# A change to a kernel

A Trainium2 kernel in raw Bass. Each change is traced through the code before it is run; then its result is given, and at the end why.

## The inputs

From the reference program:

~~~python
D_MODEL = 1024
BATCH = 1
SEQ = 128
DEPTH = 2
DEC_BATCH = 1
DEC_SEQ = 512
PAST_LEN = 256
GRID_W = 64
HEAD_DIM = 64
W_A = D_MODEL // 4
W_B = D_MODEL // 2
W_C = D_MODEL - W_A - W_B
H_A = W_A // HEAD_DIM
HD_A = HEAD_DIM
RWKV_DECAY_LORA = 64
RWKV_ICLR_LORA = 64
RWKV_GATE_LORA = 128
DECAY_SCALE = 0.606531
H_B = W_B // HEAD_DIM
DV = HEAD_DIM
DK = HEAD_DIM // 2
ROPE_PAIRS = DK // 4
ROPE_BASE = 10000.0
Q_BLOCK = 128
LRU_BW = HEAD_DIM
LRU_BLOCKS = W_C // LRU_BW
CONV_W = 4
CONV_LEFT = 2
LRU_C = 8.0
PEER_HEADS = 8
PEER_N_KEYS = 128
PEER_TOPK = 16
PEER_DQ = 256
N_EXPERTS = PEER_N_KEYS ** 2
PEER_BLOCK = 128
D_IN = 3 * W_A + 3 * W_B + 2 * W_C
SPLIT_POINTS = (W_A, 2 * W_A, 3 * W_A, 3 * W_A + W_B, 3 * W_A + 2 * W_B, 3 * W_A + 3 * W_B, 3 * W_A + 3 * W_B + W_C)
RMS_EPS = 1e-6
GN_EPS = 64e-5
kernel_name = 'hybrid_diffusion_rwkv7_diffattn_rglru_peer_step'
~~~

The reference program's inputs, by name, type and shape:

~~~text
x_prompt: float32 [1, 128, 1024]
x_sample: float32 [1, 512, 1024]
c: float32 [1, 1024]
cache_k: float32 [1, 2, 8, 256, 64]
cache_v: float32 [1, 2, 8, 256, 64]
state_rwkv: float32 [1, 2, 2, 4, 64, 64]
state_lru: float32 [1, 2, 2, 256]
c_ctx: float32 [1024]
mod_w: float32 [2, 1024, 6144]
mod_b: float32 [2, 6144]
norm1_g: float32 [2, 1024]
norm2_g: float32 [2, 1024]
w_in: float32 [2, 1024, 2816]
w_out: float32 [2, 1024, 1024]
rwkv_w0: float32 [2, 2, 256]
rwkv_wA: float32 [2, 2, 1024, 64]
rwkv_wB: float32 [2, 2, 64, 256]
rwkv_a0: float32 [2, 2, 256]
rwkv_aA: float32 [2, 2, 1024, 64]
rwkv_aB: float32 [2, 2, 64, 256]
rwkv_gA: float32 [2, 1024, 128]
rwkv_gB: float32 [2, 128, 256]
rwkv_kk: float32 [2, 256]
rwkv_ka: float32 [2, 256]
rwkv_rk: float32 [2, 4, 64]
rwkv_ln_g: float32 [2, 256]
diff_lq1: float32 [2, 32]
diff_lk1: float32 [2, 32]
diff_lq2: float32 [2, 32]
diff_lk2: float32 [2, 32]
diff_subln_g: float32 [2, 64]
lru_conv_w: float32 [2, 4, 256]
lru_conv_b: float32 [2, 256]
lru_wa: float32 [2, 2, 4, 64, 64]
lru_ba: float32 [2, 2, 256]
lru_wx: float32 [2, 2, 4, 64, 64]
lru_bx: float32 [2, 2, 256]
lru_lambda: float32 [2, 2, 256]
peer_wq: float32 [2, 1024, 2048]
peer_keys: float32 [2, 8, 2, 128, 128]
peer_u: float32 [2, 16384, 1024]
peer_v: float32 [2, 16384, 1024]
final_norm_g: float32 [1024]
~~~

## The kernel

This version passes the check below. Parts that the changes do not touch are left out, as marked.

~~~python
import itertools
from contextlib import ExitStack
import numpy as np
import concourse.bass as bass
from concourse import mybir
F32 = mybir.dt.float32
U32 = mybir.dt.uint32
F32R = mybir.dt.float32r
BF16 = mybir.dt.bfloat16
ALU = mybir.AluOpType
ACT = mybir.ActivationFunctionType
AX = mybir.AxisListType
P = 128
D = 1024
DEPTH = 2
NS = 512
NPR = 128
NT = NS + NPR
TILES = NT // P
PAST = 256
GRID_W = 64
KC = D // P
HD = 64
CA = 2
HA = 4
# ... lines 26 to 30 left out
CH = 64
PH = 8
TOPK = 16
NKEY = 128
# ... lines 35 to 43 left out
CI = {}
# ... lines 45 to 50 left out
VI = {}
# ... lines 52 to 96 left out
    def sb(self, st, name, shape, dt=F32):
        self.n += 1
        return st.enter_context(self.nc.sbuf_tensor(f"{name}_{self.n}", shape, dt))
class LayerVectors:
    def __init__(self, g, l):
# ... lines 102 to 104 left out
        def v(name, a=0, b=None):
            at, w = VI[name]
# ... lines 107 to 115 left out
    def products(self, ve):
        g, c = self.g, self.c
        lq = self.v("lq").rearrange("p (a k) -> p a k", a=4)
        for i in range(2):
            c.then(ve.tensor_tensor(g.tiny[:, 8:8 + DK], lq[:, 2 * i, :], lq[:, 2 * i + 1, :], ALU.mult))
            c.then(ve.tensor_reduce(g.tiny[:, i:i + 1], g.tiny[:, 8:8 + DK], AX.X, ALU.add))
# ... lines 122 to 149 left out
def gemm(g, name, weights, n_out, R, SR, rhs, take, source, prefetch=None):
# ... lines 151 to 153 left out
    with ExitStack() as st, nc.Block() as block:
        before = source(st)
        raw = g.sb(st, f"{name}_raw", [P, R, KC, P])
        hi = g.sb(st, f"{name}_hi", [P, SR, KC, P], F32R)
        lo = g.sb(st, f"{name}_lo", [P, SR, KC, P], F32R)
# ... lines 159 to 213 left out
        def _(ve):
# ... lines 215 to 220 left out
            def turn(i, last):
                for j in range(R):
                    ve.wait_ge(ready, i * R + (j + 1 + SR))
                    take(ve, i * R + j, g.ps[:, 2 * j:2 * j + 2, 0:H2]).then_inc(taken, 1)
                    if not (last and j + SR >= R):
                        low(i, j + SR)
# ... lines 227 to 239 left out
class Modulation:
    def __init__(self, g, st, weights, out, n, ring, name="mod"):
        self.g, self.weights, self.out, self.n = g, weights, out, n
        self.R = ring
        self.ring = g.sb(st, "mod_ring", [P, ring, MC, MP])
        self.rows = g.sb(st, "mod_rows", [P, 2, MP])
        self.w_in = [g.sem(f"{name}_w_loaded{i}") for i in range(ring)]
        self.used, self.row, self.turned, self.taken = (
            g.sem(f"{name}_{x}") for x in ("halves_used", "row_taken", "transposed", "columns_taken"))
# ... lines 249 to 258 left out
        for half in range(2):
# ... lines 260 to 265 left out
    def turn(self, pe, i):
        pe.wait_ge(self.row, i + 1)
        if i >= 1:
            pe.wait_ge(self.taken, i)
        for c in range(MP // P):
            mm = pe.matmul(self.g.ps[:, 7, 2 * c:2 * c + 2], self.rows[:, i % 2, c * P:(c + 1) * P], self.g.groups[:, :],
                           start=True, stop=True)
        mm.then_inc(self.turned, 1)
# ... lines 274 to 323 left out
    v, ve = g.v, c.eng
# ... lines 325 to 329 left out
def norm_programs(g, st, name, out, gain, shift, squares, low=None, kept=None, roots=None, chunks=None):
# ... lines 331 to 337 left out
        for kc in range(KC):
# ... lines 339 to 344 left out
        for kc in range(KC):
# ... lines 346 to 354 left out
        for kc in range(KC):
# ... lines 356 to 367 left out
        for kc in range(KC):
# ... lines 369 to 377 left out
def split_programs(g, name, src, hi, lo):
# ... lines 379 to 381 left out
        for kc in chunks:
            nc.scalar.activation(hi[:, kc, :], src[:, kc, :], ACT.Copy).then_inc(high, 1)
    def lows(ve, chunks):
        for kc in chunks:
            ve.wait_ge(high, kc + 1)
            ve.tensor_tensor(lo[:, kc, :], src[:, kc, :], hi[:, kc, :].bitcast(F32), ALU.subtract).then_inc(low, 1)
    first, rest = range(KC // 2), range(KC // 2, KC)
# ... lines 389 to 393 left out
VP = 2 * P
# ... lines 395 to 406 left out
        self.last = g.sb(st, "last", [P, 2, CC])
# ... lines 408 to 438 left out
        for u, first in enumerate(self.GATE_COLUMN):
# ... lines 440 to 457 left out
        for u, first in enumerate(self.GATE_COLUMN):
# ... lines 459 to 464 left out
        for u, first in enumerate(self.GATE_COLUMN):
# ... lines 466 to 481 left out
        before = [x for x in range(4) if self.GATE_COLUMN[x] + 1 <= self.GATE_COLUMN[u] + (2 if root else 1)]
# ... lines 483 to 489 left out
        for u, first in enumerate(self.GATE_COLUMN):
# ... lines 491 to 512 left out
        for u, first in enumerate(self.GATE_COLUMN):
# ... lines 514 to 521 left out
def proj_stage(g, l, lora):
# ... lines 523 to 527 left out
    loaded, rot, cosd, sind, added = (g.sem(f"rope_{x}") for x in ("consts_loaded", "rotated", "cos_done", "sin_done", "added"))
    key_squared, key_summed, key_taken, key_logs, key_roots, lora_in = (
        g.sem(x) for x in ("key_squared", "key_summed", "key_sums_taken", "key_logs", "key_roots", "lora_in"))
    with ExitStack() as st, nc.Block() as block:
# ... lines 532 to 536 left out
        hi = g.sb(st, "proj_hi", [P, W, KC, P], F32R)
        lo = g.sb(st, "proj_lo", [P, W, KC, P], F32R)
# ... lines 539 to 545 left out
        def weights(n):
# ... lines 547 to 549 left out
            at = i * VP + value_slots(i)[0].index(n % W) * P
# ... lines 551 to 567 left out
        def _(sync):
            vectors.load(sync)
            for n in range(NW):
# ... lines 571 to 573 left out
                if n == W - 1:
                    lru.load(sync)
                    at = CI["cos"][0]
# ... lines 577 to 615 left out
        def _(pe):
# ... lines 617 to 656 left out
            for i in range(NV):
                pe.wait_ge(w_lo, NPROJ + 2 * i + 2)
                at = value_slots(i)[1]
# ... lines 660 to 718 left out
def head_sums(g, pe, src, ready, done, n_chunks=CA, first_bank=0):
# ... lines 720 to 881 left out
    return sum(key_halves(i) for i in range(u)) + half + 1
# ... lines 883 to 887 left out
def mix_stage(g, l, keep):
# ... lines 889 to 891 left out
    loaded, zeroed, stored, own, final = (g.sem(f"scan_{x}") for x in ("loaded", "zeroed", "stored", "steps", "final_states"))
    state_in = g.sem("scan_state_loaded")
    bt_ready, bt_taken, tok_ready, tok_taken = (
# ... lines 895 to 899 left out
    A, B, C, W, S = 0, 1, 2, 3, 4
    OUT = CA * P
    with ExitStack() as st, nc.Block() as block:
# ... lines 903 to 923 left out
        def half(i, dr):
# ... lines 925 to 952 left out
        def _(pe):
# ... lines 954 to 972 left out
            def hop(name, step, added):
                ts = [tile(step, dr) for dr in range(2)]
                if name == "pairs":
                    for dr in range(2):
                        for c in range(CA):
                            for f in blocks:
                                for h in range(2):
                                    rows, at = slice(h * HD, (h + 1) * HD), (2 * dr + c) * 2 * CH
# ... lines 981 to 983 left out
                elif name == "lower":
                    for dr in range(2):
                        for c in range(CA):
                            for f in blocks:
                                for h in range(2):
                                    rows, at = slice(h * HD, (h + 1) * HD), (2 * dr + c) * CH
# ... lines 990 to 994 left out
                elif name.startswith("square") or name == "inverse":
# ... lines 996 to 1014 left out
                    if name in XWITH:
                        for u in range(2 * HA):
                            for f in blocks:
                                at = u % HA * 2 * CH
# ... lines 1019 to 1027 left out
                    if name == "inverse":
                        for dr, c, h, rows in units:
                            col = c * P + h * HD
                            for i, f in enumerate(blocks):
                                at = half(i, dr) * CA * P + col
                                mm = pe.matmul(g.ps[f, B, at:at + HD], mk[f, dr, c, h, 0, :], g.vtok[f, ts[dr], col:col + HD], start=True, stop=True)
                        mm.then_inc(tok_ready, 1)
                else:
# ... lines 1036 to 1042 left out
                    elif name.startswith("sa"):
                        for c in range(CA):
                            for h in range(2):
                                at = c * P + h * HD
# ... lines 1047 to 1050 left out
                    else:
                        for c in range(CA):
# ... lines 1053 to 1056 left out
                            for j in range(2):
                                for h in range(2):
                                    for dr in range(2):
                                        rows, at = slice(h * HD, (h + 1) * HD), c * P + h * HD
# ... lines 1061 to 1088 left out
            def turn(u, k):
                pe.wait_ge(comb, u + 1)
                if half_count(u, k) >= 2:
                    pe.wait_ge(pt_ready, half_count(u, k) - 1)
                if u >= 2:
                    pe.wait_ge(o_taken, u // 2)
                keys = half_keys(u, k)
                for j in range((keys.stop - keys.start) // P):
                    at = keys.start + j * P
                    mm = pe.transpose(g.ps[:, W, j * P:(j + 1) * P], pd[:, u % 2, at:at + P], g.ident)
                mm.then_inc(t_ready, 1)
# ... lines 1100 to 1195 left out
        def _(ve):
# ... lines 1197 to 1201 left out
            def take(step, name, sums):
# ... lines 1203 to 1222 left out
                elif name in XWITH:
                    ve.wait_ge(xready, sums)
                    ve.tensor_copy(pw.rearrange("p (d h) n -> p d h n", d=2), pair_sums[:, :, :, 0, :]).then_inc(byv, 1)
                    last = ve.tensor_tensor(x.rearrange("p (d h) n -> p d h n", d=2), x.rearrange("p (d h) n -> p d h n", d=2),
# ... lines 1227 to 1231 left out
                elif name == "inverse":
                    last = ve.tensor_tensor(x, x, by_unit(C), ALU.add)
                else:
                    i = int(name[-1])
                    if name.startswith("rhs"):
                        ve.wait_ge(tok_taken, step + 1)
                        last = ve.tensor_tensor(rh[:, :], tv[:, i, :], g.ps[:, A, 0:CA * P], ALU.add)
                    elif name.startswith("sa"):
                        last = ve.tensor_copy(sa[:, :], g.ps[:, B, 0:CA * P])
                    else:
                        o.then(ve.tensor_tensor(szt[:, :, :, :].rearrange("p d c n -> p d (c n)"), sz[:, :, :, :].rearrange("p d c n -> p d (c n)"),
                                                g.ps[:, B:C + 1, 0:CA * P], ALU.add))
                        for dr in range(2):
                            ch = 2 * ts[dr] + half(i, dr)
                            for c in range(CA):
                                last = ve.scalar_tensor_tensor(sz[:, dr, c, :], szt[:, dr, c, :], pc[:, dr, c, ch:ch + 1],
# ... lines 1248 to 1250 left out
                        if i == 1:
                            for dr in range(2):
                                out = g.outT[:, 0:CA, ts[dr] * P:(ts[dr] + 1) * P]
                                o.wait()
                                last = ve.tensor_tensor(out, out, half_bank((A, B)[dr], 1), ALU.add)
# ... lines 1256 to 1303 left out
def mix_finish(g, l, keep):
# ... lines 1305 to 1309 left out
    with ExitStack() as st, nc.Block() as block:
# ... lines 1311 to 1313 left out
        flat = lambda n: g.flat[:, 1024 * (n % 2):1024 * (n % 2) + NT]
# ... lines 1315 to 1351 left out
        def _(ve):
# ... lines 1353 to 1359 left out
            for c in range(CB + CA):
                ve.wait_ge(sums, SQUARES + c + 1)
                ve.tensor_scalar(s[:, c, :], flat(SQUARES + c), 1.0 / HD, SUB_EPS if c < CB else GN_EPS, ALU.mult, ALU.add).then_inc(taken, 1)
            for c in range(CA):
                ve.wait_ge(sums, BONUS + c + 1)
                ve.tensor_tensor(bo[:, c, :], flat(BONUS + c), g.proj[:, V0 + c, :], ALU.mult).then_inc(taken, 1)
# ... lines 1366 to 1381 left out
def residual_take(g, part):
    def take(ve, oc, sums):
        for a, b in ((0, H2), (H2, NS), (NS, NT)):
            c, h = int(a >= NS), a // H2
# ... lines 1386 to 1389 left out
    return take
AHEAD = 64
IN_SELECT = 52
# ... lines 1393 to 1399 stand in the diff
        self.u = g.sb(st, "u", [P, U_RING, KC, P])
        self.hh = g.sb(st, "hh", [P, 2, ND])
        self.u_in = [g.sem(f"u_loaded{i}") for i in range(U_RING)]
        self.spilled = [g.sem(f"hidden_stored{i}") for i in range(2)]
        self.h_ready, self.h_taken = (g.sem(f"exp_{x}") for x in ("h_ready", "h_taken"))
    def load(self, sync, n, slot, first=False):
        if not first:
            sync.wait_ge(self.h_ready, n - U_RING + 1)
        sync.dma_start(self.u[:, slot, :, :], self.g.dram["peer_u"][self.l, n]).then_inc(self.u_in[slot], 16)
    def products(self, pe, slot, bank, chunks):
        for kc in chunks:
            mm = pe.matmul(self.g.ps[:, bank, 0:ND], self.u[:, slot, kc, :], self.x[:, kc, 0:ND], start=(kc == 0), stop=(kc == KC - 1))
        return mm
    def hidden(self, pe, n, times, first=False):
        pe.wait_ge(self.u_in[n % U_RING], times * 16)
        if not first:
            pe.wait_ge(self.h_taken, n - 1)
        self.products(pe, n % U_RING, n % 2, range(KC)).then_inc(self.h_ready, 1)
    def gelu(self, act, n, slot):
        act.wait_ge(self.h_ready, n + 1)
        return self.g.nc.scalar.activation(self.hh[:, slot, :], self.g.ps[:, slot, 0:ND], ACT.Gelu)
    def gelu_to_spill(self, act, n, slot, times, first=False):
        if not first:
            act.wait_ge(self.spilled[slot], times * 16)
        self.gelu(act, n, slot).then_inc(self.h_taken, 1)
    def spill(self, sync, n, slot):
        sync.wait_ge(self.h_taken, n + 1)
        sync.dma_start(self.g.dram["hidden"][:, bass.ds(n, 1), :], self.hh[:, slot, :].unsqueeze(1)).then_inc(self.spilled[slot], 16)
class Gathered:
    def __init__(self, g, st):
        self.rows = [g.sb(st, "rows", [P, P], U32) for _ in range(SPARSE)]
        self.share = [g.sb(st, "share", [P, P]) for _ in range(SPARSE)]
        self.act = [g.sb(st, "act", [P, P]) for _ in range(SPARSE)]
        self.acc = g.sb(st, "acc", [P, SPARSE, D])
        self.g = g
    def row_numbers(self, ve, k, x, first, second, base):
        k.then(ve.scalar_tensor_tensor(self.act[x][:, :], first, float(NKEY), second, ALU.mult, ALU.add))
        k.then(ve.tensor_scalar(self.rows[x][:, :], self.act[x][:, :], base, None, ALU.add))
    def gather(self, pool, table, x, slot, to):
        rows = bass.IndirectOffsetOnAxis(self.rows[x][:, slot:slot + 1], 0)
        return pool.indirect_dma_start(to, None, table, rows)
    def dot(self, ve, row, x, slot):
        return ve.scalar_tensor_tensor(row, row, 1.0, self.acc[:, x, :], ALU.mult, ALU.mult, accum_out=self.act[x][:, slot:slot + 1])
# ... lines 1443 to 1450 stand in the diff
    nc = 2 * PH
    order = [("column", 0), ("column", 1), ("scores", 0)]
    for i in range(2, nc):
# ... lines 1454 to 1461 left out
    for t in range(1, TILES):
# ... lines 1463 to 1470 left out
def select_stage(g, l, h, v16, i16, sel, hid, own):
    nc, d = g.nc, g.dram
    NC = 2 * PH
# ... lines 1474 to 1478 left out
    turned_h, tok_ready, listed, used = (g.sem(f"ahead_{x}") for x in ("h_turned", "h_ready", "rows_listed", "rows_used"))
    row_in = [g.sem(f"ahead_gathered{i}") for i in range(SELECT_RING)]
    g.gathers += row_in
    TAIL = P - TOPK // 2
# ... lines 1483 to 1489 stand in the diff
        return len(tiles_of(i)) * P
    with ExitStack() as st, nc.Block() as block:
        norm = norm_programs(g, st, "norm2", h, lambda kc, c: g.gain[:, 1, kc, c:c + 1],
# ... lines 1493 to 1501 stand in the diff
        ranks = g.sb(st, "ranks", [P, 2, TOPK, PH], BF16)
        iota16 = g.sb(st, "iota16", [P, TOPK, TOPK, PH], BF16)
        top = g.sb(st, "top", [P, PH, TOPK])
        pos = g.sb(st, "pos", [P, PH, TOPK], U32)
        hi = g.sb(st, "hi", [P, 2, PH, TOPK], U32)
# ... lines 1507 to 1511 left out
        ring = g.sb(st, "ring", [P, SELECT_RING, D])
        @block.sync
        def _(sync):
            def load_w(i):
                if i >= Q_RING:
                    sync.wait_ge(ready, i - Q_RING + 1)
                sync.dma_start(raw[:, i % Q_RING, :, :], d["peer_wq"][l, i % NC]).then_inc(w_in[i % Q_RING], 16)
# ... lines 1519 to 1521 left out
            for u in range(U_RING):
                hid.load(sync, u, u, first=True)
            for what, i in order:
                if what == "column" and i + Q_RING < 2 * NC:
                    load_w(i + Q_RING)
                elif what == "block":
                    hid.load(sync, i + U_RING, i % U_RING)
# ... lines 1529 to 1539 stand in the diff
                return pe.matmul(g.ps[:, SUMS + i % 2, 0:width(i)], raw[:, i % Q_RING, kc, :], h[:, kc, tokens_of(i)],
                                 start=(kc == 0), stop=(kc == KC - 1))
            def column(i):
                pe.wait_ge(w_in[i % Q_RING], 16 * (i // Q_RING + 1))
# ... lines 1544 to 1547 left out
            def scores(i):
# ... lines 1549 to 1553 left out
                for x in range(len(tiles_of(i))):
                    mm = pe.matmul(g.ps[:, SCORES, x * P:(x + 1) * P], q[:, i % 2, x * P:(x + 1) * P], kt[:, i % NC, :],
                                   start=True, stop=True)
                mm.then_inc(sc_ready, 1)
            def turned(t):
                pe.wait_ge(out_ready, t + 1)
                if t > SPARSE:
                    pe.wait_ge(tr_tk, t - SPARSE)
                for j in range(3):
                    mm = pe.transpose(g.ps[:, TURNED, j * P:(j + 1) * P], res[:, j, :, :].rearrange("p h k -> p (h k)"), g.ident)
                mm.then_inc(tr, 1)
            def tokens_first(x):
                if x:
# ... lines 1567 to 1573 stand in the diff
            for i in range(2):
                pe.wait_ge(w_in[i], 16)
            for kc in range(KC):
                pe.wait_ge(norm["chunk"], kc + 1)
# ... lines 1578 to 1593 left out
        def _(act):
# ... lines 1595 to 1599 left out
            def scores(i):
                act.wait_ge(sc_ready, i + 1)
                if i >= S_RING:
                    act.wait_ge(sc_used, i - S_RING + 1)
                nc.scalar.activation(s[:, i % S_RING, 0:len(tiles_of(i)), :], g.ps[:, SCORES, 0:width(i)], ACT.Copy).then_inc(sc_taken, 1)
            norm["scalar_first"](act)
            norm["scalar"](act)
            for what, i in order:
# ... lines 1608 to 1613 left out
                elif what == "tokens":
                    act.wait_ge(turned_h, i + 1)
                    nc.scalar.activation(own.acc[:, i, :], g.flat[:, 512 * TOKENS:512 * TOKENS + D], ACT.Copy).then_inc(tok_ready, 1)
                elif what == "turn":
                    act.wait_ge(tr, i - SPARSE + 1)
                    nc.scalar.activation(sel[:, :, ORDER[i] * P:(ORDER[i] + 1) * P], g.ps[:, TURNED, 0:3 * P], ACT.Copy).then_inc(tr_tk, 1)
# ... lines 1620 to 1623 left out
        def _(ve):
# ... lines 1625 to 1631 left out
            def second(i):
# ... lines 1633 to 1636 left out
                for x, t in enumerate(tiles_of(i)):
                    f = ve.max_index(i16[:, t, i % NC, 0:8], v16[:, t, i % NC, 0:8], s[:, i % S_RING, x, :])
# ... lines 1639 to 1643 left out
                for x, t in enumerate(tiles_of(i)):
                    k.did(ve.max(v16[:, t, i % NC, 8:16], s2[:, i % 2, x, :]))
                second_at[i] = k.n
            def last(i):
                k.upto(second_at[i])
# ... lines 1649 to 1661 stand in the diff
                    k.did(ve.max(best[:, i, 0:8], values[:, i, :]))
                dots(1)
                k.wait()
                for i in range(PH):
                    k.did(ve.match_replace(scratch[:, i, :], best[:, i, 0:8], values[:, i, :], NEG))
                    k.did(ve.max_index(index[:, i, 0:8], best[:, i, 0:8], values[:, i, :]))
# ... lines 1668 to 1677 left out
            def select(t, dots):
                at = ORDER[t]
# ... lines 1680 to 1738 left out
                if t < SPARSE:
                    flat = [res[:, c, :, :].rearrange("p h k -> p (h k)") for c in range(2)]
                    own.row_numbers(ve, k, t, *flat, g.v("rows"))
                    ve.sem_inc(listed, 1)
                    k.then(ve.tensor_tensor(own.share[t][:, :].rearrange("p (h k) -> p h k", h=PH), res[:, 2, :, :], each, ALU.mult))
# ... lines 1744 to 1747 left out
            for i in range(NC):
                best(i)
                if i >= 1:
                    last(i - 1)
                second(i)
# ... lines 1753 to 1759 stand in the diff
                dots(1)
                if i > NC:
                    last(i - 1)
                dots(DOTS_A_COLUMN // 2 - 1)
                second(i)
                dots(DOTS_A_COLUMN // 2)
# ... lines 1766 to 1772 stand in the diff
NG = NKEY // GB
H2 = NT // 2
OCT = 16
# ... lines 1776 to 1779 left out
DOTS = SPARSE * P - DOTS_AHEAD
ROWS = DOTS + SPARSE * P
PER_TURN = ROWS * GB // NKEY
LEAD = 13
EARLY = 10
def row_of(m):
# ... lines 1786 to 1790 left out
    if m < 2 * P - LEAD:
        half, x = divmod(m - LEAD, 2)
# ... lines 1793 to 1796 left out
class HeadStart:
    def __init__(self, g, st, l, own):
        self.g, self.l, self.own = g, l, own
        self.v = g.sb(st, "v", [P, 2, D])
        self.ring = g.sb(st, "ring", [P, RING, D])
        self.v_in = [g.sem(f"v_loaded{i}") for i in range(2)]
        self.row_in = [g.sem(f"row_gathered{i}") for i in range(RING)]
        g.gathers += self.row_in
        self.tables = g.dram["peer_u_rows"], g.dram["peer_v"].rearrange("l i (j d) -> (l i j) d", d=D)
    def gather(self, pool, m):
        self.own.gather(pool, self.tables[m >= DOTS], *row_of(m), self.ring[:, m % RING, :]).then_inc(self.row_in[m % RING], 16)
    def load_v(self, sync, i, j):
        sync.dma_start(self.v[:, j % 2, :], self.g.dram["peer_v"][self.l, :, bass.ds((i * GB + j) * D, D)]).then_inc(self.v_in[j % 2], 16)
def gates_stage(g, l, sel, hid, store, head):
# ... lines 1811 to 1814 left out
    with ExitStack() as st, nc.Block() as block:
# ... lines 1816 to 1822 left out
        NO = GT_N // OCT
# ... lines 1824 to 1858 left out
        def _(pe):
            def tile(t, q, i, last):
                n, slot = t + (N0 + 1), (q + 1) % U_RING
                for o in range(NO):
# ... lines 1863 to 1866 left out
                    for m in range(OCT):
                        at = (4 + m // 4, (m % 4) * P)
# ... lines 1869 to 1873 left out
                    if not (last and q == U_RING - 1):
# ... lines 1875 to 1877 left out
                        half = hid.products(pe, slot, slot % 2, range(o * KC // NO, (o + 1) * KC // NO))
# ... lines 1879 to 1883 left out
        def _(act):
# ... lines 1885 to 1894 left out
            def tile(t, q, i, last):
# ... lines 1896 to 1898 left out
                for o in range(NO):
# ... lines 1900 to 1904 left out
                    nc.scalar.activation(stage[:, b, :, o * OCT:(o + 1) * OCT],
                                         g.flat[:, OCT * P:2 * OCT * P].rearrange("p (n b) -> p b n", n=OCT), ACT.Copy).then_inc(taken, 1)
# ... lines 1907 to 1909 left out
        def _(sync):
            def tile(t, q, i, last):
# ... lines 1912 to 1915 left out
                sync.dma_start(d["gates"][:, :, bass.ds(t, 1), :],
                               stage[:, q % 2, :, :].rearrange("p (g b) n -> p g (b n)", b=GB).unsqueeze(2)).then_inc(store[q % 2], 16)
# ... lines 1918 to 1924 left out
def experts_stage(g, l, hid, gates_stored, own, sel, head):
    nc, d = g.nc, g.dram
    YN = 2 * (ND // P)
    Y0 = 2
    v_in, v, row_in, ring = head.v_in, head.v, head.row_in, head.ring
    s_in = [g.sem(f"spill_loaded{i}") for i in range(2)]
    g_in = g.sem("gates_loaded")
    v_hi, v_lo, weighed, w_hi, w_lo, added = (
        g.sem(f"exp_{x}") for x in ("v_high", "v_low", "weighed", "w_high", "w_low", "block_added"))
    u_hi, u_lo, x_hi, x_lo = (g.sem(f"exp_{x}") for x in ("u_high", "u_low", "x_high", "x_low"))
    used, acted, shared = (g.sem(f"own_{x}") for x in ("rows_used", "acts_ready", "acts_weighed"))
    hh = hid.hh
    with ExitStack() as st, nc.Block() as block:
        gw = sel[:, :, :].rearrange("p a n -> p (a n)")[:, 0:TG * GB * GT_N].rearrange("p (t b n) -> p t b n", t=TG, b=GB)
        x2 = [g.sb(st, f"x{x}", [P, KC, ND], F32R) for x in ("hi", "lo")]
        u2 = [g.sb(st, f"u{x}", [P, 2, KC, P], F32R) for x in ("hi", "lo")]
        v2 = [g.sb(st, f"v{x}", [P, GB, D], F32R) for x in ("hi", "lo")]
        w2 = [g.sb(st, f"w{x}", [P, GB, ND], F32R) for x in ("hi", "lo")]
        ha = hid.u[:, 2, :, :].rearrange("p c n -> p (c n)")[:, 0:2 * ND].rearrange("p (b n) -> p b n", n=ND)
        LAST = NG - 1
        def gates_done(eng):
            for q in range(2):
                eng.wait_ge(gates_stored[q], 16 * (TG // 2 + 1))
        def hidden_stored(eng):
            for q in range(2):
                eng.wait_ge(hid.spilled[q], 16 * (AHEAD // 2))
        @block.gpsimd
        def _(pool):
            for m in range(RING, ROWS):
                pool.wait_ge(used, m - RING + 1)
                head.gather(pool, m)
# ... lines 1956 to 1962 stand in the diff
                               d["gates"][:, bass.ds(i, 1), :, :].rearrange("p g t m -> p (g t m)")).then_inc(g_in, 16)
            def load_spilled(i, b):
                sync.dma_start(ha[:, b, :], d["hidden"][:, bass.ds(i * 2 + b, 1), :].rearrange("p o n -> p (o n)")).then_inc(s_in[b], 16)
            def turn(i, spilled, more):
                for j in (2, 3):
                    sync.wait_ge(v_lo, i * GB + (j - 1))
                    head.load_v(sync, i, j)
                if spilled:
                    for b in range(2):
                        sync.wait_ge(w_lo, i * GB + (b + 1))
                        load_spilled(i + 1, b)
                    for j in (2, 3):
                        sync.wait_ge(v_lo, i * GB + (j + 1))
                        head.load_v(sync, i + 1, j - 2)
                    sync.wait_ge(weighed, i * GB + GB)
                    load_gates(i + 1)
                if more:
                    for b in range(2):
                        load_u(i + 1, b)
            hidden_stored(sync)
            for b in range(2):
                load_spilled(0, b)
# ... lines 1985 to 1991 stand in the diff
            turn(LAST, False, False)
# ... lines 1993 to 1999 stand in the diff
                                start=(kc == 0), stop=(kc == KC - 1))
                mm.then_inc(hid.h_ready, 1)
            def output(i, j, first=False, last=False):
                pe.wait_ge(v_lo, i * GB + (j + 1))
                pe.wait_ge(w_lo, i * GB + (j + 1))
                for n in range(YN):
                    t, half = divmod(n, 2)
# ... lines 2007 to 2019 stand in the diff
        @block.scalar
        def _(act):
# ... lines 2022 to 2031 stand in the diff
                act.wait_ge(added, i * GB + (j + 1))
                nc.scalar.activation(v2[0][:, j, :], v[:, j % 2, :], ACT.Copy).then_inc(v_hi, 1)
            def w_high(i, j):
                act.wait_ge(weighed, i * GB + (j + 1))
                h = (ha if j < 2 else hh)[:, j % 2, :]
                nc.scalar.activation(w2[0][:, j, :], h, ACT.Copy).then_inc(w_hi, 1)
            def turn(i, last):
                for j in (2, 3):
                    v_high(i, j)
                    hid.gelu(act, i * 2 + (AHEAD + j - 2), j - 2).then_inc(hid.h_taken, 1)
                    w_high(i, j)
                if not last:
                    for b in range(2):
                        u_high(i + 1, b)
                    for j in range(2):
                        v_high(i + 1, j)
                    for j in range(2):
                        w_high(i + 1, j)
            def gelu_own(x):
# ... lines 2051 to 2068 stand in the diff
            gelu_own(1)
            with act.Fori(at, LAST) as i:
                turn(i, False)
            turn(LAST, True)
        @block.vector
        def _(ve):
            def x_low(half):
                kc = slice(half * KC // 2, (half + 1) * KC // 2)
# ... lines 2077 to 2083 stand in the diff
                ve.tensor_tensor(v2[1][:, j, :], v[:, j % 2, :], v2[0][:, j, :].bitcast(F32), ALU.subtract).then_inc(v_lo, 1)
            def weigh(i, j):
                if j < 2:
                    ve.wait_ge(g_in, i * 16 + 16)
                    ve.wait_ge(s_in[j], i * 16 + 16)
                else:
                    ve.wait_ge(hid.h_taken, i * 2 + (AHEAD + j - 1))
                h = (ha if j < 2 else hh)[:, j % 2, :].rearrange("p (t n) -> p t n", n=GT_N)
                ve.tensor_tensor(h, gw[:, :, j, :], h, ALU.mult).then_inc(weighed, 1)
            def w_low(i, j):
                ve.wait_ge(w_hi, i * GB + (j + 1))
                h = (ha if j < 2 else hh)[:, j % 2, :]
                ve.tensor_tensor(w2[1][:, j, :], h, w2[0][:, j, :].bitcast(F32), ALU.subtract).then_inc(w_lo, 1)
            def weights_of(x):
                ve.wait_ge(acted, x + 1)
                ve.tensor_tensor(own.act[x][:, :], own.act[x][:, :], own.share[x][:, :], ALU.mult).then_inc(shared, 1)
                ve.wait_ge(shared, x + 1)
            def row(m):
                x, slot = row_of(m)
                r = ring[:, m % RING, :]
                if m >= DOTS and slot == 0:
                    weights_of(x)
                ve.wait_ge(row_in[m % RING], 16 * (m // RING + 1))
                if m < DOTS:
                    own.dot(ve, r, x, slot).then_inc(used, 1)
                    return
                w, acc = own.act[x][:, slot:slot + 1], own.acc[:, x, :]
                ve.wait_ge(used, row_before(m) + 1)
                if slot == 0:
                    ve.tensor_scalar(acc, r, w, None, ALU.mult).then_inc(used, 1)
                else:
                    ve.scalar_tensor_tensor(acc, r, w, acc, ALU.mult, ALU.add).then_inc(used, 1)
            def turn(i, last):
                at = iter(range(EARLY + i * PER_TURN if i else EARLY, min(EARLY + (i + 1) * PER_TURN, ROWS)))
                def rows(n):
                    for m in itertools.islice(at, n):
                        row(m)
                v_low(i, 2)
                rows(1)
                weigh(i, 2)
                rows(1)
                w_low(i, 2)
                v_low(i, 3)
                rows(1)
                weigh(i, 3)
                rows(1)
                w_low(i, 3)
                rows(1)
                if not last:
                    u_low(i + 1, 0)
                rows(1)
                if not last:
                    u_low(i + 1, 1)
                rows(2)
                if not last:
                    v_low(i + 1, 0)
                rows(2)
                if not last:
                    v_low(i + 1, 1)
                rows(1)
                if not last:
                    weigh(i + 1, 0)
                rows(1)
                if not last:
                    weigh(i + 1, 1)
                    w_low(i + 1, 0)
# ... lines 2150 to 2173 stand in the diff
    nc = g.nc
    tr, tk, moved = g.sem("fold_transposed"), g.sem("fold_taken"), g.sem("fold_sums_moved")
    tiles = [*range(TILES - SPARSE, TILES), *range(TILES - SPARSE)]
    with ExitStack() as st, nc.Block() as block:
        y = g.sb(st, "y", [P, TILES - SPARSE, D])
        @block.scalar
        def _(act):
            for t in range(TILES - SPARSE):
                nc.scalar.activation(y[:, t, :], g.flat[:, 1024 * (t + 1):1024 * (t + 2)], ACT.Copy).then_inc(moved, 1)
        @block.tensor
        def _(pe):
            for n, t in enumerate(tiles):
                if n >= 4:
                    pe.wait_ge(tk, n - 3)
                if n:
# ... lines 2189 to 2195 stand in the diff
        def _(ve):
            for n, t in enumerate(tiles):
                ve.wait_ge(tr, n + 1)
                c = int(t == TILES - 1)
                for kc in range(KC):
                    at = 1024 * (n % 4) + kc * P
                    x = g.xT[:, kc, t * P:(t + 1) * P]
                    i = ve.scalar_tensor_tensor(x, g.flat[:, at:at + P], g.modT[:, 5 * KC + kc, c:c + 1], x, ALU.mult, ALU.add)
                i.then_inc(tk, 1)
def build(nc, dram):
    ctx = ExitStack()
    with ctx:
        g = Program(nc, ctx, dram)
        g.ps = ctx.enter_context(nc.psum_tensor("ps", [P, 8, 512], F32))
        g.flat = g.ps[:, :, :].rearrange("p b n -> p (b n)")
        g.xT = g.sb(ctx, "xT", [P, KC, NT])
        g.keep = g.sb(ctx, "keep", [P, NKEEP])
        g.ident, g.ones, g.bones, g.iota = (g.keep[:, i * P:(i + 1) * P] for i in range(4))
# ... lines 2214 to 2230 left out
        with nc.Fori(0, DEPTH) as l:
# ... lines 2232 to 2237 left out
                    g.h2 = [g.sb(s2, f"h{x}", [P, KC, NT], F32R) for x in ("hi", "lo")]
# ... lines 2239 to 2250 left out
                    out2 = [g.sb(s2, f"out{x}", [P, KC, NT], F32R) for x in ("hi", "lo")]
# ... lines 2252 to 2255 left out
            with ExitStack() as s1:
                h = g.sb(s1, "h", [P, KC, NT])
                hid = HiddenAhead(g, s1, l, h)
                own = Gathered(g, s1)
# ... lines 2260 to 2286 left out
def constants():
# ... lines 2288 to 2295 left out
    row, col = (tok // GRID_W).astype(np.float32), (tok % GRID_W).astype(np.float32)
# ... lines 2297 to 2385 left out
~~~

## The check

Each version is built for the chip and then run in the instruction-level simulator with its race detector on. The run must end, and the outputs must be finite and agree with the reference within bounds. A version can fail by a data race, a semaphore race, a deadlock, NaN or inf, wrong values, a read of memory that it has not written, or a refusal by the build. The simulator fills memory that was never written with NaN and refuses most reads of bytes that still belong to an earlier tile. The race detector takes semaphore waits and drains, with what follows from them, as order. Queue order serves between TensorE's matmuls and transposes, except in the row-tile case below; on another engine it does not order a compute instruction's write after an earlier compute instruction's read, whatever the distance. It also counts as data races, when nothing orders them, two engines on one PSUM bank and 32-partition quadrant, reads included; two matmuls from different row tiles of one tiling mode into one bank and quadrant; and two Pool instructions in which different Q7 cores both read or both write the same 16 partitions, the cores being counted from each operand's start partition. A wait on an engine's compute instruction covers its earlier compute instructions. Most reads of SBUF or PSUM bytes last written under another tensor's name are refused, padding included.

## Change 1, to the kernel above

~~~diff
--- before.py
+++ after.py
@@ -1393,7 +1393,7 @@
 U_RING = 4
 SPARSE = 2
 ND = NT - SPARSE * P
-ORDER = [*range(TILES - SPARSE, TILES), *range(TILES - SPARSE)]
+ORDER = [TILES - 1, TILES - 2, *range(TILES - SPARSE)]
 class HiddenAhead:
     def __init__(self, g, st, l, x):
         self.g, self.l, self.x = g, l, x
@@ -1443,8 +1443,9 @@
 Q_RING = 4
 S_RING = 3
 SELECT_RING = 8
-DOTS_AHEAD = 128
-DOTS_A_COLUMN = 4
+DOTS_AHEAD = 160
+DOTS_A_COLUMN = 6
+DOTS_IN_TILE = (0, 10, 18, 18, 18)
 FIRST_OF_TILE = (0, 16, 25, 34, 43, IN_SELECT)
 TURN_AT, EXP_AT = 3, 6
 def tensor_order():
@@ -1483,7 +1484,7 @@
     TOKENS, TURNED, SUMS, SCORES = 2, 4, 5, 7
     order = tensor_order()
     def tiles_of(i):
-        return range(TILES - SPARSE, TILES) if i < NC else range(TILES - SPARSE)
+        return range(TILES - 1, TILES) if i < NC else range(TILES - 1)
     def tokens_of(i):
         return slice(tiles_of(i).start * P, tiles_of(i).stop * P)
     def width(i):
@@ -1493,9 +1494,9 @@
                              lambda kc, c: g.modT[:, 3 * KC + kc, c:c + 1], h, roots=sel[:, 0:2, :])
         raw = g.sb(st, "query_raw", [P, Q_RING, KC, P])
         kt = g.sb(st, "kt", [P, NC, P])
-        q = g.sb(st, "q", [P, 2, ND])
-        s = g.sb(st, "s", [P, S_RING, TILES - SPARSE, NKEY])
-        s2 = g.sb(st, "s2", [P, 2, TILES - SPARSE, NKEY])
+        q = g.sb(st, "q", [P, 2, NS])
+        s = g.sb(st, "s", [P, S_RING, TILES - 1, NKEY])
+        s2 = g.sb(st, "s2", [P, 2, TILES - 1, NKEY])
         cand = g.sb(st, "cand", [P, PH, NKEY])
         c2 = g.sb(st, "cand_rest", [P, PH, NKEY])
         ids = g.sb(st, "ids", [P, 2, TOPK, PH], BF16)
@@ -1529,11 +1530,13 @@
                     hid.spill(sync, i, i % 2)
         @block.gpsimd
         def _(pool):
-            pool.wait_ge(listed, 1)
             for m in range(DOTS_AHEAD):
+                x, slot = divmod(m, P)
+                if slot == 0:
+                    pool.wait_ge(listed, x + 1)
                 if m >= SELECT_RING:
                     pool.wait_ge(used, m - SELECT_RING + 1)
-                own.gather(pool, d["peer_u_rows"], 0, m, ring[:, m % SELECT_RING, :]).then_inc(row_in[m % SELECT_RING], 16)
+                own.gather(pool, d["peer_u_rows"], x, slot, ring[:, m % SELECT_RING, :]).then_inc(row_in[m % SELECT_RING], 16)
         @block.tensor
         def _(pe):
             def chunk(i, kc):
@@ -1567,7 +1570,7 @@
                     pe.wait_ge(tok_ready, x)
                 at = 512 * TOKENS
                 for kc in range(KC):
-                    mm = pe.transpose(g.flat[:, at + kc * P:at + (kc + 1) * P], hid.x[:, kc, ND + x * P:ND + (x + 1) * P], g.ident)
+                    mm = pe.transpose(g.flat[:, at + kc * P:at + (kc + 1) * P], hid.x[:, kc, ORDER[x] * P:(ORDER[x] + 1) * P], g.ident)
                 mm.then_inc(turned_h, 1)
             norm["tensor"](pe)
             keep_warm(g, pe, TURNED, 4)
@@ -1649,13 +1652,13 @@
                 for x, t in enumerate(tiles_of(i)):
                     k.did(ve.max_index(i16[:, t, i % NC, 8:16], v16[:, t, i % NC, 8:16], s2[:, i % 2, x, :]))
             in_columns = NC * DOTS_A_COLUMN
-            in_tile = (DOTS_AHEAD - in_columns) // (TILES - 1)
+            assert in_columns + sum(DOTS_IN_TILE) == DOTS_AHEAD
             def dots_from(first, count):
                 ahead = iter(range(first, first + count))
                 def dots(n):
                     for m in itertools.islice(ahead, n):
                         ve.wait_ge(row_in[m % SELECT_RING], 16 * (m // SELECT_RING + 1))
-                        own.dot(ve, ring[:, m % SELECT_RING, :], 0, m).then_inc(used, 1)
+                        own.dot(ve, ring[:, m % SELECT_RING, :], *divmod(m, P)).then_inc(used, 1)
                 return dots
             def top16(values, scratch, best, index, dots):
                 for i in range(PH):
@@ -1753,7 +1756,7 @@
             last(NC - 1)
             k.wait()
             select(0, dots_from(0, 0))
-            ve.wait_ge(tok_ready, 1)
+            ve.wait_ge(tok_ready, SPARSE)
             dots = dots_from(0, in_columns)
             for i in range(NC, 2 * NC):
                 best(i)
@@ -1766,7 +1769,7 @@
             last(2 * NC - 1)
             k.wait()
             for t in range(1, TILES):
-                select(t, dots_from(in_columns + (t - 1) * in_tile, in_tile))
+                select(t, dots_from(in_columns + sum(DOTS_IN_TILE[:t]), DOTS_IN_TILE[t]))
 GT_N = 32
 TG = ND // GT_N
 GB = 4
@@ -1956,7 +1959,7 @@
         @block.sync
         def _(sync):
             def load_u(i, b):
-                sync.wait_ge(u_lo, i * 2 + (b + 1))
+                sync.wait_ge(u_lo, i * 2 + (b - 1))
                 sync.dma_start(hid.u[:, b, :, :], d["peer_u"][l, i * 2 + (AHEAD + 2 + b)]).then_inc(hid.u_in[b], 16)
             def load_gates(i):
                 sync.dma_start(gw[:, :, :, :].rearrange("p t b n -> p (t b n)"),
@@ -1985,7 +1988,8 @@
             gates_done(sync)
             load_gates(0)
             for b in range(2):
-                load_u(0, b)
+                sync.wait_ge(hid.h_ready, AHEAD + b + 1)
+                sync.dma_start(hid.u[:, b, :, :], d["peer_u"][l, AHEAD + 2 + b]).then_inc(hid.u_in[b], 16)
             with sync.Fori(0, LAST - 1) as i:
                 turn(i, True, True)
             turn(LAST - 1, True, False)
@@ -1993,7 +1997,7 @@
         @block.tensor
         def _(pe):
             def hidden(i, b):
-                pe.wait_ge(u_lo, i * 2 + (b + 1))
+                pe.wait_ge(u_lo, i * 2 + (b - 1))
                 pe.wait_ge(hid.h_taken, i * 2 + (AHEAD + b - 1))
                 for kc in range(KC):
                     mm = split3(pe, g.ps[:, b, 0:ND], [x[:, b, kc, :] for x in u2], [x[:, kc, :] for x in x2],
@@ -2007,13 +2011,19 @@
                     mm = split3(pe, g.ps[:, Y0 + n, :], [x[:, j, t * P:(t + 1) * P] for x in w2],
                                 [x[:, j, half * 512:(half + 1) * 512] for x in v2], start=first, stop=last)
                 mm.then_inc(added, 1)
-            def turn(i, first=False, last=False):
+            def outputs(i, first=False, last=False):
+                for j in range(GB):
+                    output(i, j, first and j == 0, last and j == GB - 1)
+            def turn(i, last=False):
                 for b in range(2):
                     hidden(i, b)
-                for j in range(GB):
-                    output(i, j, first and j == 0, last and j == GB - 1)
+                outputs(i, last=last)
+            for b in range(2):
+                pe.wait_ge(hid.u_in[b], 16 * (AHEAD // U_RING + 1))
+                pe.wait_ge(hid.h_taken, AHEAD + b - 1)
+                hid.products(pe, b, b, range(KC)).then_inc(hid.h_ready, 1)
+            outputs(0, first=True)
             pe.wait_ge(x_lo, 2)
-            turn(0, first=True)
             with pe.Fori(1, LAST) as i:
                 turn(i)
             turn(LAST, last=True)
@@ -2022,10 +2032,9 @@
             def x_high(half):
                 kc = slice(half * KC // 2, (half + 1) * KC // 2)
                 nc.scalar.activation(x2[0][:, kc, :], hid.x[:, kc, 0:ND], ACT.Copy).then_inc(x_hi, 1)
-            def u_high(i, b, first=False):
+            def u_high(i, b):
                 act.wait_ge(hid.u_in[b], i * 16 + 16 * (AHEAD // U_RING + 1))
-                if not first:
-                    act.wait_ge(hid.h_ready, i * 2 + (AHEAD + b - 1))
+                act.wait_ge(hid.h_ready, i * 2 + (AHEAD + b - 1))
                 nc.scalar.activation(u2[0][:, b, :, :], hid.u[:, b, :, :], ACT.Copy).then_inc(u_hi, 1)
             def v_high(i, j):
                 act.wait_ge(v_in[j % 2], i * 32 + 16 * (j // 2 + 1))
@@ -2051,18 +2060,16 @@
                 if (x + 1) * P > DOTS_AHEAD:
                     act.wait_ge(used, (x + 1) * P - DOTS_AHEAD)
                 nc.scalar.activation(own.act[x][:, :], own.act[x][:, :], ACT.Gelu).then_inc(acted, 1)
-            x_high(0)
-            u_high(0, 0, first=True)
-            x_high(1)
-            u_high(0, 1, first=True)
+            act.sem_inc(added, GB)
+            for j in range(2):
+                v_high(0, j)
+            gelu_own(0)
             hidden_stored(act)
             gates_done(act)
-            act.sem_inc(added, GB)
-            gelu_own(0)
-            for j in range(2):
-                v_high(0, j)
             for j in range(2):
                 w_high(0, j)
+            for half in range(2):
+                x_high(half)
             at = (DOTS - EARLY) // PER_TURN + 1
             with act.Fori(0, at) as i:
                 turn(i, False)
@@ -2077,7 +2084,7 @@
                 ve.wait_ge(x_hi, half + 1)
                 ve.tensor_tensor(x2[1][:, kc, :], hid.x[:, kc, 0:ND], x2[0][:, kc, :].bitcast(F32), ALU.subtract).then_inc(x_lo, 1)
             def u_low(i, b):
-                ve.wait_ge(u_hi, i * 2 + (b + 1))
+                ve.wait_ge(u_hi, i * 2 + (b - 1))
                 ve.tensor_tensor(u2[1][:, b, :, :], hid.u[:, b, :, :], u2[0][:, b, :, :].bitcast(F32), ALU.subtract).then_inc(u_lo, 1)
             def v_low(i, j):
                 ve.wait_ge(v_hi, i * GB + (j + 1))
@@ -2150,24 +2157,21 @@
                 rows(1)
                 if not last:
                     w_low(i + 1, 1)
-            x_low(0)
             row(0)
-            u_low(0, 0)
-            row(1)
-            x_low(1)
-            row(2)
-            u_low(0, 1)
-            for m in range(3, EARLY - 4):
-                row(m)
+            for j in range(2):
+                v_low(0, j)
+                row(1 + j)
             gates_done(ve)
             for j in range(2):
-                v_low(0, j)
-                row(EARLY - 4 + j)
-            for j in range(2):
                 weigh(0, j)
-                row(EARLY - 2 + j)
+                row(3 + j)
             for j in range(2):
                 w_low(0, j)
+            for half in range(2):
+                row(5 + half)
+                x_low(half)
+            for m in range(7, EARLY):
+                row(m)
             for i in range(NG):
                 turn(i, i == LAST)
 def fold_stage(g, acc):
@@ -2189,7 +2193,7 @@
                     pe.wait_ge(moved, min(n, TILES - SPARSE))
                 for kc in range(KC):
                     at = 1024 * (n % 4) + kc * P
-                    src = (y[:, t, :] if t < TILES - SPARSE else acc[:, t - (TILES - SPARSE), :])[:, kc * P:(kc + 1) * P]
+                    src = (y[:, t, :] if t < TILES - SPARSE else acc[:, ORDER.index(t), :])[:, kc * P:(kc + 1) * P]
                     mm = pe.transpose(g.flat[:, at:at + P], src, g.ident)
                 mm.then_inc(tr, 1)
         @block.vector
~~~

### Trace

1. Hunks in order.
 - ORDER becomes [4,3,0,1,2].
 - DOTS_AHEAD 128→160, DOTS_A_COLUMN 4→6, new DOTS_IN_TILE.
 - tiles_of: the first pass is tile 4, the second tiles 0–3. q, s and s2 grow.
 - The Pool gathers by divmod(m, P), with a `listed` wait for each tile.
 - `tokens_first` reads the columns of ORDER[x].
 - dots use divmod; the wait on `tok_ready` becomes SPARSE; select takes DOTS_IN_TILE.
 - `load_u`, `hidden` and `u_low` thresholds fall by 2; two explicit loads appear on sync.
 - PE computes blocks 64 and 65 with plain `hid.products`, then `outputs(0)`, and only then waits on `x_lo`.
 - ACT and DVE prologues are reordered, without u_high/u_low for i=0.
 - fold picks `acc[:, ORDER.index(t)]`.

2. Is each selected tile scored in time? Columns 0..15 cover tokens 512:640, tile 4, width 128. `select(0)` uses ORDER[0]=4. Columns 16..31 cover 0:512, width 512, which is exactly one 2 KiB PSUM bank (SUMS 5 or 6). SCORES bank 7 takes x=0..3, columns 0:512. `select(1)` uses tile 3 after `last(31)`. v16/i16 are indexed by the true tile t and s/s2 by the local x, at most 3, within TILES-1=4. For turns i=2..4, ORDER[i]=0,1,2, so `sel` columns stay in 0:384. Coverage is complete.

3. Space. q +1024 B, s +1536 B, s2 +1024 B: 3584 B more per partition. The total cannot be formed, since the widths of several left-out tensors are not printed. The large visible ones (xT 20480, h 20480, u 16384, raw 16384, ring 32768, acc 8192, kt 8192) leave considerable room below about 208 KiB.

4. Dot indices. The columns use 16×6=96, split per column as 1+2+3=6. Sum of DOTS_IN_TILE is 64, so the assert holds at 160. select(1): m=96..105; select(2): 106..123; select(3): 124..141; select(4): 142..159. m=128 is tile 1 slot 0. The Pool waits `listed`≥2 there, raised in select(1), two selects before the consumer. For that gather the Pool also needs used≥121, which DVE reaches in select(2). The last, m=159, needs used≥152; slot 7, semaphore 16·20=320. No cycle appears.
 Do the `dots(n)` calls of a tile consume 18? Those lines are partly left out; a tile formerly took 16. Nothing printed shows a shortage.

5. Does a tile 1 dot find its operands? `row_numbers` writes act[1] as scratch, then rows[1], through `k.then`; `listed` rises afterwards. The dot overwrites act[1] slots from select(3) on. acc[:,1,:] comes from ACT's "tokens" copy, and the wait `tok_ready`≥2 covers both copies. Tokens 0 transposes h columns 512:640 and tokens 1 columns 384:512, matching ORDER. Could that wait hang, if "tokens",1 stood behind scores that need DVE to free the three s slots? The placement is in the left-out part of `tensor_order`; no printed line puts it late.

6. Experts constants. DOTS=256-160=96, ROWS=352, PER_TURN=352·4//128=11. The slots in a turn sum to at least 12, enough for 11. Turn 0: 10..20; turn 7: 87..97; turn 31: only 351. All 352 rows are reached. `gelu_own(0)`: 128>160 is false, so no wait; its dots ended in an earlier block. `gelu_own(1)` waits used≥96. `at`=86//11+1=8, so it follows ACT turns 0..7, while DVE finishes m=95 in turn 7. Row 96 needs acted≥1 for tile 0, already given. Tile 1 slot 0 is not before 96+13=109, turn 9, so it cannot block ACT's turn 7. The body of `row_of` for m<DOTS is left out; its surrounding constants are parametric.

7. Blocks 64 and 65. PE waits u_in[b]≥16·17=272 and h_taken≥63, 64. The former `u_high(0,b)` waited on that same 272 with no load in this stage, so the earlier stages deliver it. Product 64 writes bank 0, whose former occupant, block 62, is taken at 63; product 65 does likewise in bank 1. Each accumulates kc 0..7 with start and stop set. h_ready reaches 65 and 66. hid.x is h in plain F32 and is not rewritten.

8. Does the new DMA overwrite hid.u[:,b] too soon? sync waits `h_ready`≥65+b, attached to the last matmul reading slot b. It loads blocks 66 and 67 and raises u_in to 288. u_high(1,b) waits 16+272=288: exact. No two DMAs on one u_in semaphore are in flight together, because PE's 272 wait precedes that h_ready. This heeds the Trainium skill's DMA page on shared completion semaphores.

9. Shifted counts. i=1: u_high makes u_hi 1, 2; u_low waits 1, 2; hidden(1,b) waits u_lo 1, 2; load_u(1,b) waits 1, 2 and loads 68, 69. Middle i=15: u_low waits 29, 30, matching 14 earlier pairs. Last: load_u(30,b) loads 126, 127; u_high(31) waits 31·16+272=768, matching 31 loads past 272. u_high(i,b) waits h_ready≥2i+63+b, so the previous reader of u2 has ended. Every threshold fits.

10. Prologue cycle? ACT: added += 4, v_high(0,0..1), gelu_own(0), w_high(0,0..1), x_high. DVE: row 0, v_low and rows 1, 2, weigh with rows 3, 4, w_low, row 5, x_low(0), row 6, x_low(1), rows 7..9. All rows 0..9 run once. ACT w_high needs weighed 1, 2, which DVE gives before asking for w_hi. x_low asks for x_hi only after w_low, in ACT's order. PE outputs(0) needs v_lo and w_lo up to 4 from turn 0; its j=2 weigh needs h_taken≥65, from a gelu fed by h_ready 65, already issued. ACT's v_high(1,0) needs added≥5: PE's output(0,0) needs only v_lo 1 and w_lo 1. PE's x_lo≥2 comes from the prologue. Nothing closes a loop.

11. Remaining hazards. Can `added` be met by two engines' increments? v_high(0,j) needs 1 and 2 after ACT's own +4, and PE's first increment depends on a later w_high. hh slots: `hidden_stored(act)` precedes turn 0's gelu. PE starts writing banks 0 and 1 while no other engine reads them except gelu of the same block, behind h_ready; outputs use banks 2–7.

12. x2 is read by PE only after x_lo≥2, and x_low follows x_hi, so `hidden(1,0)` reads written bytes. Before that, the plain products use no x2 or u2.

13. fold: t=3 takes acc 1 and t=4 takes acc 0, as ORDER put them. The tile order and the modulation column c are unchanged.

14. The riskiest new access is sync's reload of hid.u[:,b], closed by `sync.wait_ge(hid.h_ready, AHEAD + b + 1)`. What stays open is only in left-out lines: the place of tokens 1, the number of dots calls in a select, and row_of. No printed line fails, so the forecast is a pass.

Verdict before the run: it passes the check (chance of passing: 80 in 100).

### Result

The version read memory that it had not written, or went out of bounds.

~~~text
RuntimeError: Attempt to read data for sbuf tensor stage_110 (id: 115) accessed memory that's potentially conflicting with
  - vlo_116 (line 99, 
~~~

## Trying a fix

The message, cut after "(line 99,", reports a read of `stage_110` on bytes now belonging to `vlo_116`. `stage` is the gates stage's staging tensor, likely released before `v2` is placed; its reads are the DMAs to `d["gates"]` that raise `store`, which likely arrives here as `gates_stored`. The end of a block does not show those DMAs finished; `gates_done` does. Before the change both `v_high(0, j)` and `v_low(0, j)` followed it. The change puts `v_low` ahead of `gates_done(ve)`, and `v_high`, which feeds it, ahead of `gates_done(act)`, so the write can precede a store's read. The repair tried here puts the wait before the first write of either half of `v2`. Both engines get it: ordering DVE alone leaves `v2[0]` exposed, should it overlap too.

~~~diff
--- before.py
+++ after.py
@@ -2062,9 +2062,9 @@
                 nc.scalar.activation(own.act[x][:, :], own.act[x][:, :], ACT.Gelu).then_inc(acted, 1)
             act.sem_inc(added, GB)
-            for j in range(2):
-                v_high(0, j)
             gelu_own(0)
             hidden_stored(act)
             gates_done(act)
+            for j in range(2):
+                v_high(0, j)
             for j in range(2):
                 w_high(0, j)
@@ -2159,8 +2159,8 @@
                     w_low(i + 1, 1)
             row(0)
+            gates_done(ve)
             for j in range(2):
                 v_low(0, j)
                 row(1 + j)
-            gates_done(ve)
             for j in range(2):
                 weigh(0, j)
~~~

Every write of `v2`, `w2`, `x2` and `u2` now follows `gates_done` on its own engine, so no staging read can find their bytes replaced. The moved waits depend only on DMAs issued earlier, and no count changes: `gelu_own(0)` still has no wait and `v_high` still finds `added` at 4. PE's new products write only PSUM. The remaining risk is a later fault in left-out lines, such as the place of tokens 1 or the dots calls. Chance of passing: 85 in 100.

The patched version passed the check.

The run confirms that the fault is gone and that no second one was hidden behind it; the patched version was not run on a chip. The patch cures the fault. It gives up the early start of `v_high(0, j)` and `v_low(0, j)` ahead of the stores, and holds rows 1 and 2 as well, which could stay ahead of `gates_done(ve)`. The ACT hunk was not tested alone, but by the code it orders both halves: each `v_low(0, j)` waits on `v_hi`, which only `v_high(0, j)` raises, so behind ACT's `gates_done` both writes follow the stores and the DVE move adds no order that they need. That `stage` is released before `v2` is placed was guessed from left-out lines.

## Why change 1 failed

The rule comes from the message and the code: bytes of a tensor may not be rewritten under another name while a DMA out of them is unfinished. Before the change `gates_done`, up to 16·(12//2+1)=112 on each semaphore, stood ahead of the first write of `v2` on both engines.

In allocation order `x2` takes 24576 bytes per partition, `u2` 16384 and each `v2` half 16384, so `v2[1]` covers offsets 57344 to 73728 from the start of these tensors.

A chip could be harmed (not run): the Trainium skill's DMA page says only the full increment shows completion, so a store could carry `v2` values into `gates`.

The trace in hindsight. Step 10 went wrong. It lists "ACT: added += 4, v_high(0,0..1), gelu_own(0), w_high(0,0..1)" and DVE's "v_low and rows 1, 2, weigh", leaves `gates_done` out of both lists, and tests only for a cycle. It treated moving a write ahead of a wait as a question of deadlock alone.

The printed code showed more. Of the tensors that this stage allocates, only `x2` and `u2`, allocated first, were written above `gates_done` before the change. Neither ACT nor DVE needs that wait for `gw`, whose load has its own `g_in`, so a guard over memory reused from `gates_stage` was the reading to test.

Step 11 considered `hidden_stored` for `hh` but not its neighbour `gates_done`. Step 12 checked that `x2` is written before it is read, and no step asked what earlier tensor `v2` lies on. Step 14 consequently named the wrong riskiest access and left the reuse of the staging bytes off its list of what stays open; the `hid.u` reload is indeed closed by `h_ready`, and the patched version passes with it unchanged.

To carry over. When a prologue is reordered across a wait on an earlier stage's DMA stores, check every tensor now written before that wait against the buffers those stores read, using allocation order and byte sizes. A wait with no data use on its engine may be guarding reused space.
